# A change to a kernel

A Trainium2 kernel in raw Bass. Each change is traced through the code before it is run; then its result is given, and at the end why.

## The inputs

From the reference program:

~~~python
D_MODEL = 1024
BATCH = 1
SEQ = 1024
DEPTH = 2
CHUNK = 64
N_MIXERS = 2
EPS = 1e-6
RET_HEADS = 4
RET_QK_DIM = D_MODEL // RET_HEADS
RET_V_DIM = 2 * D_MODEL // RET_HEADS
RET_QK_WIDTH = RET_HEADS * RET_QK_DIM
RET_WIDTH = RET_HEADS * RET_V_DIM
ROPE_BASE = 10000.0
ATT_HEADS = 16
ATT_HEAD_DIM = 2 * D_MODEL // ATT_HEADS
ATT_WIDTH = ATT_HEADS * ATT_HEAD_DIM
LEFT_CHUNKS = 8
BAND = (LEFT_CHUNKS + 1) * CHUNK
MAX_REL = 2 * CHUNK
N_RET_LAYERS = (DEPTH + 1) // 2
N_ATT_LAYERS = DEPTH // 2
DEPTH_2 = 1
POOL_WINDOWS = (2, 4, 8, 16)
POOL_WIDTH = D_MODEL // 2
POOL_GROUP = POOL_WIDTH // len(POOL_WINDOWS)
N_HEADS = 8
QK_NOPE = 64
QK_ROPE = 32
QK_HEAD = QK_NOPE + QK_ROPE
V_HEAD = 64
ATTN_WIDTH = N_HEADS * V_HEAD
Q_LORA = D_MODEL // 4
KV_LORA = D_MODEL // 8
MIX_WIDTH = POOL_WIDTH + ATTN_WIDTH
IN_SPLITS = (POOL_WIDTH, POOL_WIDTH, Q_LORA, KV_LORA, QK_ROPE, ATTN_WIDTH)
IN_WIDTH = sum(IN_SPLITS)
ROPE_THETA = 10000.0
Q_BLOCK = 128
def setup_inputs(seed=0):
    out = dict(first_inputs(seed))
    for name, value in second_inputs(seed + 1).items():
        if name != "x":
            out[name + "_2"] = value
    return out
def setup_inputs(seed=0):
    import zlib
    import numpy as np
    out = dict(_drawn_inputs(seed))
    spreads = {}
    factors = {'att_q_g': 8.0,
     'att_k_g': 8.0,
     'att_rel_bias': 2.772,
     'ada_b_2': 6.256,
     'norm_g_2': 6.959,
     'pool_scale_2': 8.0,
     'g_q_lat_2': 8.0,
     'w_uq_2': 5.587,
     'g_kv_lat_2': 8.0,
     'g_qnorm_2': 8.0,
     'g_knorm_2': 8.0}
    for name, (base, spread) in spreads.items():
        noise = np.random.default_rng([zlib.crc32(name.encode()), seed]).standard_normal(out[name].shape)
        drawn = base * np.exp(spread * noise) if base else spread * noise
        out[name] = __import__('jax').numpy.asarray(drawn.astype(out[name].dtype))
    for name, factor in factors.items():
        out[name] = (out[name] * factor).astype(out[name].dtype)
    return out
~~~

## The kernel

This version passes the check below. Parts that the changes do not touch are left out, as marked.

~~~python
from contextlib import ExitStack
import math
import numpy as np
import concourse.bass as bass
from concourse import mybir
F32 = mybir.dt.float32
F32R = mybir.dt.float32r
I32 = mybir.dt.int32
ALU = mybir.AluOpType
ACT = mybir.ActivationFunctionType
AX = mybir.AxisListType
P = 128
D = 1024
S = 1024
NT = S // P
KD = D // P
EPS = 1e-6
NEG = -1e30
RING = 8
STAGE = 4
RET_GROUPS, RET_SLOTS = 4, 32
ATT_GROUPS, ATT_SLOTS = 4, 40
# ... lines 23 to 25 left out
MIX0 = ATT0 + ATT_GROUPS * ATT_SLOTS
SLOTS = MIX0 + MIX_SLOTS
ADA = KD + 1
PIECES = 6
# ... lines 30 to 32 left out
LH, LQK, LNOPE, LROPE, LV = 8, 96, 64, 32, 64
QLAT, KVLAT = 256, 128
LATW = QLAT + KVLAT + LROPE
HR = LROPE // 2
# ... lines 37 to 44 left out
def build_program(nc, t, stop_after=3):
    with ExitStack() as ctx:
# ... lines 47 to 62 left out
        slots_run = (ATT0, MIX0, SLOTS, SLOTS)[stop_after]
        b = {}
        w_hi = sb("w_hi", [P, RING, 512], F32R)
        w_lo = sb("w_lo", [P, RING, 512], F32R)
        stage = sb("stage", [P, STAGE, 512])
        ident = sb("ident", [P, P])
        ones = sb("ones", [P, 2])
        eps = sb("eps", [P, 1])
        ccol = sb("ccol", [P, 5, KD])
        gate = sb("gate", [P, D])
        st = sb("st", [P, 192])
        gains = sb("gains", [P, 16])
        qk_rows = sb("qk_rows", [P, 2, LROPE])
        ps = ctx.enter_context(nc.psum_tensor("ps", [P, 8, 512], F32))
        psf = ps[:, :, :].rearrange("p b n -> p (b n)")
        overlay("region_h", 64,
# ... lines 79 to 89 stand in the diff
                 ("r_tmp", [P, 512], F32), ("r_decay", [P, NT * P], F32), ("r_s", [P, 2, S], F32),
                 ("r_gn", [P, 512], F32), ("r_x", [P, 4, 512], F32),
                 1, ("cos", [P, S], F32), ("sin", [P, S], F32)],
                [48, ("ada_c", [P, ADA, 512], F32), 14, ("acc", [P, 3, 512], F32)],
                [4, ("a_q", [P, GH, S], F32), 4, ("a_k", [P, GH, S], F32), ("a_v", [P, NT, 512], F32),
                 ("a_g", [P, GH, S], F32), ("a_bias", [P, 2, BANDW], F32), ("a_p", [P, 3, BANDW], F32),
                 ("a_pT", [P, 2, BANDW], F32), ("a_o", [P, 512], F32), 0.5, ("a_sq", [P, S], F32)],
                [("a_ohi", [P, GH, S], F32R), 4, ("a_olo", [P, GH, S], F32R), 41, ("a_x", [P, 4, 512], F32)],
                [("l_lat", [P, NT, LATW], F32), ("l_u", [P, 4, PADW], F32), ("l_gp", [P, 4, S], F32),
                 ("l_sum", [P, 2, PADW], F32), ("l_ga", [P, 2, 512], F32), ("l_y", [P, 2, 512], F32),
                 ("l_pw", [P, 4, P], F32), ("l_edge", [P, 4, 2, 8], F32), ("l_e8", [P, 2, 8], F32)],
                [("l_q", [P, NT, LH * LQK], F32), ("l_k", [P, NT, LH * LQK], F32),
                 ("l_v", [P, NT, LH * LV], F32), ("l_tmp", [P, 2, S], F32),
                 ("l_qlhi", [P, 2, S], F32R), ("l_qllo", [P, 2, S], F32R), ("l_klhi", [P, S], F32R),
                 ("l_kllo", [P, S], F32R), ("cos2", [P, NT, HR], F32), ("sin2", [P, NT, HR], F32)],
# ... lines 105 to 111 stand in the diff
                           "r_gn", "r_x", "cos", "sin", "ada_c", "acc"))
        (a_q, a_k, a_v, a_g, a_bias, a_p, a_pT, a_o, a_ohi, a_olo, a_x, a_sq) = (
            b[n] for n in ("a_q", "a_k", "a_v", "a_g", "a_bias", "a_p", "a_pT", "a_o",
                           "a_ohi", "a_olo", "a_x", "a_sq"))
        (l_lat, l_u, l_gp, l_sum, l_ga, l_y, l_pw, l_edge, l_e8, l_q, l_k, l_v, l_tmp, l_qlhi, l_qllo,
         l_klhi, l_kllo, cos2, sin2, l_qT, l_kT, l_p, l_pT, l_sg, l_o, l_x, l_t) = (
            b[n] for n in ("l_lat", "l_u", "l_gp", "l_sum", "l_ga", "l_y", "l_pw", "l_edge", "l_e8", "l_q",
                           "l_k", "l_v", "l_tmp", "l_qlhi", "l_qllo", "l_klhi", "l_kllo", "cos2", "sin2",
                           "l_qT", "l_kT", "l_p", "l_pT", "l_sg", "l_o", "l_x", "l_t"))
        w_landed = [sem(f"w_landed{n}") for n in range(STAGE)]
# ... lines 122 to 125 left out
        ada_in = [sem(f"ada_in{n}") for n in range(PIECES)]
        c_ready = sem("c_ready")
        dve_init = sem("dve_init")
        mod_done = sem("mod_done")
        mod_copied = sem("mod_copied")
        mod_stored = sem("mod_stored")
        pos_in = sem("pos_in")
        res_copied = sem("res_copied")
        rope_chain = sem("rope_chain")
        rope_reduced = sem("rope_reduced")
# ... lines 136 to 139 left out
        n_gate = sem("n_gate")
# ... lines 141 to 150 left out
        bank_free = {l: sem(f"bank_free{l}") for l in "ram"}
# ... lines 152 to 194 left out
        l_chain = sem("l_chain")
# ... lines 196 to 212 left out
        l_upfree = sem("l_upfree")
# ... lines 214 to 227 left out
        l_sgin = sem("l_sgin")
        l_gated = sem("l_gated")
        l_hi = sem("l_hi")
        l_lo = sem("l_lo")
# ... lines 232 to 238 stand in the diff
            if h == LH - 1:
                return (l_k if k else l_q)[:, :, 0:P]
            flat = (l_kT if k else l_qT)[:, :] if h % 2 == 0 else b["turned_k" if k else "turned_q"][:, :]
            return flat.rearrange("p (m n) -> p m n", m=NT)
        def rope_parts(src, m):
            x = src[:, m].rearrange("p (h n) -> p h n", h=LH)
            return x[:, :, LNOPE:LNOPE + HR], x[:, :, LNOPE + HR:]
# ... lines 246 to 249 left out
            return (NT + 2) * h + 2 + i + ((i > 2) + (i > 4) if h + 1 < heads else 0)
        block = ctx.enter_context(nc.Block())
        @block.sync
        def _(sp):
# ... lines 254 to 261 stand in the diff
                    sp.dma_start(stage[:, n], t["w"][bass.ds(i * STAGE + n, 1)].rearrange(
                        "a p n -> (a p) n")).then_inc(w_landed[n], 16)
        @block.gpsimd
        def _(pool):
            pool.wait_ge(dve_init, 2)
            def stream(first, count):
                with pool.Fori(first // RING, (first + count) // RING) as i:
                    for n in range(RING):
                        pool.wait_ge(w_landed[n % STAGE], i * (16 * RING // STAGE) + 16 * (n // STAGE + 1))
                        pool.wait_ge(w_used, i * RING + n + 1)
                        pool.tensor_tensor(w_hi[:, n], stage[:, n % STAGE],
                                           ones[:, 0:1].to_broadcast([P, 512]), ALU.mult).then_inc(w_rounded, 1)
                        pool.wait_ge(w_rounded, i * RING + n + 1)
                        pool.tensor_tensor(w_lo[:, n], stage[:, n % STAGE], w_hi[:, n].bitcast(F32),
# ... lines 276 to 280 left out
            for m in range(NT):
# ... lines 282 to 286 left out
                chained(pool.tensor_tensor(x, x, st[:, 64 + m * LH:64 + (m + 1) * LH].unsqueeze(2)
                                           .to_broadcast([P, LH, LQK]), ALU.mult), 1)
                x1, x2 = rope_parts(l_k, m)
                (cos1, sin1), (cos2_, sin2_) = (
                    [qk_tables[:, 1, e, c, m].unsqueeze(1).to_broadcast([P, LH, HR]) for c in range(2)]
                    for e in range(2))
                pool.tensor_tensor(k_scratch[:, 0], x1, sin1, ALU.mult)
                chained(pool.tensor_tensor(k_scratch[:, 1], x2, sin2_, ALU.mult), 2)
                pool.tensor_tensor(x1, x1, cos1, ALU.mult)
                chained(pool.tensor_tensor(x2, x2, cos2_, ALU.mult), 3)
                pool.tensor_tensor(x1, x1, k_scratch[:, 1], ALU.subtract)
                chained(pool.tensor_tensor(x2, x2, k_scratch[:, 0], ALU.add), 4)
            pool.sem_inc(l_kdone, 1)
            stream(before_out, SLOTS - before_out)
        @block.tensor
        def _(pe):
            def product(out, a_hi_, a_lo_, b_hi_, b_lo_, first, last):
# ... lines 304 to 316 stand in the diff
                    elif k == KD - 1:
                        mm.then_inc(bank_done[l], 1)
            def tokens(slot0, l, wait_bank):
                for k in range(KD):
                    pe.wait_ge(w_split, slot0 + (k + 1))
                    for m in range(NT):
                        if k == 0:
                            wait_bank(m)
                        mm = product(ps[:, m], h_hi[:, k, m * P:(m + 1) * P],
                                     h_lo[:, k, m * P:(m + 1) * P], w_hi[:, k], w_lo[:, k],
                                     k == 0, k == KD - 1)
                        if m == NT - 1:
                            mm.then_inc(w_used, 1)
                        elif k == KD - 1:
                            mm.then_inc(bank_done[l], 1)
            def features(slot0, l, wait_bank):
                for k in range(KD):
                    pe.wait_ge(w_split, slot0 + (k + 1))
                    for m in range(4):
                        for a in range(2):
                            if k == 0:
                                wait_bank(2 * m + a)
                            mm = product(ps[:, 2 * m + a], w_hi[:, k, m * P:(m + 1) * P],
                                         w_lo[:, k, m * P:(m + 1) * P], h_hi[:, k, a * 512:(a + 1) * 512],
                                         h_lo[:, k, a * 512:(a + 1) * 512], k == 0, k == KD - 1)
                            if 2 * m + a == 7:
                                mm.then_inc(w_used, 1)
                            elif k == KD - 1:
                                mm.then_inc(bank_done[l], 1)
            def out_unit(l, u, o_hi, o_lo, tok, wait_free):
                wait_free(u)
                first_half = 4 * unit_of(l, u)[1]
                for k in range(4):
                    mm = product(ps[:, u % 4], o_hi[:, k, tok], o_lo[:, k, tok], w_hi[:, first_half + k],
                                 w_lo[:, first_half + k], k == 0, k == 3)
                    if k == 0 and u == (12 if l == "r" else 8):
                        mm.then_inc(w_used, 4)
                mm.then_inc(w_used, 4) if u == 15 else mm.then_inc(out_done[l], 1)
            def turn_norm(l, m):
                pe.wait_ge(n_xn, l * NT + m + 1)
                if l or m >= 2:
                    pe.wait_ge(n_lo, l * NT + m - 1)
                for k in range(KD):
# ... lines 360 to 372 stand in the diff
                pe.sem_inc(credited, FREE)
            pe.wait_ge(c_ready, 1)
# ... lines 375 to 384 stand in the diff
                w0, f0 = h * RET_SLOTS, h * (3 * NT)
                features(w0 + 8, "r", lambda n: pe.wait_ge(bank_free["r"], f0 + (n % 4 + 5)))
                tokens(w0 + 16, "r", lambda n: pe.wait_ge(bank_free["r"], f0 + (n + 9)))
                pe.wait_ge(bank_free["r"], f0 + 24)
                pe.wait_ge(r_rope, h + 1)
                def scores(i):
# ... lines 391 to 394 left out
                    for j in range(i + 1):
                        for k in range(2):
                            mm = pe.matmul(psf[:, (i % 2) * 1024 + j * P:][:, 0:P], r_k[:, k, j * P:(j + 1) * P],
                                           r_q[:, k, i * P:(i + 1) * P], start=(k == 0), stop=(k == 1))
                    mm.then_inc(r_sdone, 1)
                def values(i):
# ... lines 401 to 403 left out
                    for j in range(i + 1):
                        mm = pe.matmul(ps[:, 4 + i % 2], r_s[:, i % 2, j * P:(j + 1) * P], r_v[:, j],
                                       start=(j == 0), stop=(j == i))
                    mm.then_inc(r_odone, 1)
# ... lines 408 to 437 left out
                if not last:
                    pe.wait_ge(out_free["r"], h * 16 + 16 + FREE)
                    for m in range(NT):
                        token_tile(m, w0 + RET_SLOTS, "r",
                                   lambda m: m >= 4 and pe.wait_ge(bank_free["r"], f0 + (3 * NT + m - 3)))
# ... lines 443 to 449 left out
            def attention(g, last):
                w0, f0 = g * ATT_SLOTS + ATT0, g * (4 * NT)
                tokens(w0 + 8, "a", lambda n: pe.wait_ge(bank_free["a"], f0 + (n % 4 + 5)))
                tokens(w0 + 16, "a", lambda n: pe.wait_ge(bank_free["a"], f0 + (n + 9)))
                features(w0 + 24, "a", lambda n: pe.wait_ge(bank_free["a"], f0 + (n + 17)))
                pe.wait_ge(bank_free["a"], f0 + 32)
# ... lines 456 to 465 left out
                def scores(e):
# ... lines 467 to 472 left out
                    width = (i + 1) * P - lo
                    base = (e % 2) * 1024
                    for c in range(0, width, 512):
                        w = min(512, width - c)
                        mm = pe.matmul(psf[:, base + c:base + c + w], a_q[:, h, i * P:(i + 1) * P],
                                       a_k[:, h, lo + c:lo + c + w], start=True, stop=True)
                    mm.then_inc(a_sdone, 1)
# ... lines 480 to 486 left out
                def values(e):
# ... lines 488 to 492 left out
                    for c in range(n):
                        j = i + 1 - n + c
                        mm = pe.matmul(ps[:, 6 + i // 4, (i % 4) * P:(i % 4 + 1) * P],
                                       a_v[:, j, h * P:(h + 1) * P], a_pT[:, e % 2, c * P:(c + 1) * P],
                                       start=(c == 0), stop=(c == n - 1))
                    mm.then_inc(a_odone, 1)
# ... lines 499 to 518 left out
                if not last:
                    pe.wait_ge(out_free["a"], g * 16 + 16 + FREE)
                    for m in range(NT):
                        token_tile(m, w0 + ATT_SLOTS, "a",
                                   lambda m: m >= 4 and pe.wait_ge(bank_free["a"], f0 + (4 * NT + m - 3)))
            with pe.Fori(0, ATT_GROUPS - 1) as g:
                attention(g, False)
            attention(ATT_GROUPS - 1, True)
# ... lines 527 to 541 stand in the diff
            for n in range(3):
                pe.wait_ge(l_ylo, 2 * n + 2)
                for m in range(NT):
                    tr = pe.transpose(psf[:, n * 1024 + m * P:][:, 0:P], l_lat[:, m, n * P:(n + 1) * P],
# ... lines 546 to 549 left out
            pe.wait_ge(w_split, MIX0 + 40)
            for m in range(NT):
                if m >= 2:
                    pe.wait_ge(l_upfree, m - 1)
                bank, tok = 4 * (m % 2), slice(m * P, (m + 1) * P)
                for c in range(2):
                    for k in range(2):
                        product(ps[:, bank + c, 0:384], l_qlhi[:, k, tok], l_qllo[:, k, tok],
                                w_hi[:, 2 * c + k, 0:384], w_lo[:, 2 * c + k, 0:384], k == 0, k == 1)
                for c in range(2):
                    mm = product(ps[:, bank + 2 + c], l_klhi[:, tok], l_kllo[:, tok], w_hi[:, 4 + c],
                                 w_lo[:, 4 + c], True, True)
                mm.then_inc(w_used, 8) if m == NT - 1 else mm.then_inc(l_updone, 1)
            pe.wait_ge(l_upfree, NT)
# ... lines 564 to 573 left out
            def l_scores(e):
# ... lines 575 to 580 left out
                for c in range(2):
                    mm = pe.matmul(ps[:, 2 * (e % 2) + c].rearrange("p (m n) -> p m n", m=4), q[0:LQK, i],
                                   k[0:LQK, 4 * c:4 * c + 4], start=True, stop=True)
                mm.then_inc(l_sdone, 1)
            def l_turn(e):
                pe.wait_ge(l_prob, e + 1)
                pe.wait_ge(l_pevac, prob_unit(e, LH))
# ... lines 588 to 591 left out
            def l_values(e):
                h, i = divmod(e, NT)
                rows = slice(LV * (h % 2), LV * (h % 2) + LV)
                pe.wait_ge(l_pevac, prob_unit(e, LH) + 1)
                if h and i % 4 == 0:
                    pe.wait_ge(l_gated, 2 * h - 1 + i // 4)
                for n in range(NT):
                    mm = pe.matmul(ps[rows, 6 + i // 4, (i % 4) * P:(i % 4 + 1) * P],
                                   l_v[:, n, h * LV:(h + 1) * LV], l_pT[:, e % 2, n * P:(n + 1) * P],
                                   start=(n == 0), stop=(n == NT - 1))
                mm.then_inc(l_odone, 1)
# ... lines 603 to 616 left out
            pe.wait_ge(l_lo, 2 * LH)
            for a in range(2):
                for m in range(NT):
# ... lines 620 to 622 left out
                    for k in range(KD):
                        if m == 0:
                            pe.wait_ge(w_split, MIX0 + 40 + 8 * a + k + 1)
                        mm = product(ps[:, u % 4], h_hi[:, k, m * P:(m + 1) * P], h_lo[:, k, m * P:(m + 1) * P],
                                     w_hi[:, k], w_lo[:, k], k == 0, k == KD - 1)
                        if m == NT - 1:
                            mm.then_inc(w_used, 1)
                        elif k == KD - 1:
                            mm.then_inc(out_done["m"], 1)
        @block.scalar
        def _(act):
# ... lines 634 to 638 left out
            def norm_load(l, m):
                src = t["x"] if l == 0 else t["res"]
                act.dma_start(x_in[l][:, m % 3], src[m * P:(m + 1) * P, :]).then_inc(n_x[m % 3], 16)
            def norm_rows(l):
                act.dma_start(arow[l][:, :], t["mod"][6 * l + 2:6 * l + 4, :].rearrange("a n -> (a n)")
                              .partition_broadcast(P)).then_inc(n_rows, 16)
                act.dma_start(ngrow[l][:, :], t["norm_g"][l].partition_broadcast(P)).then_inc(n_rows, 16)
                act.dma_start(srow[l][:, :], t["mod"][6 * l:6 * l + 2, :].rearrange("a n -> (a n)")
                              .partition_broadcast(P)).then_inc(n_rows, 16)
            def norm_stats(l, m):
                e = l * NT + m
                act.wait_ge(n_x[m % 3], 16 * (l * (3, 3, 2)[m % 3] + m // 3 + 1))
                if e >= 2:
                    act.wait_ge(n_turned, e - 1)
                act.activation(xn[l][:, m % 2], x_in[l][:, m % 3], ACT.Square,
                               accum_out=st[:, m:m + 1]).then_inc(n_sq, 1)
                act.wait_ge(n_sq, e + 1)
# ... lines 656 to 664 stand in the diff
                        e = l * NT + m - 1
                        act.wait_ge(n_turned, e + 1)
                        act.activation(h_hi[:, :, (m - 1) * P:m * P],
                                       psf[:, (4 + 2 * ((m - 1) % 2)) * 512:][:, 0:D].rearrange(
                                           "p (k n) -> p k n", k=KD), ACT.Copy).then_inc(n_hi, 1)
                        if m + 2 < NT:
                            act.wait_ge(n_mul, e + 1)
                            norm_load(l, m + 2)
                    if m >= 2:
                        first_copy(m - 2)
            act.dma_start(ident[:, :], t["ident"]).then_inc(const_in, 16)
# ... lines 676 to 691 stand in the diff
            def residual_load(l, u):
                buf = r_x if l == "r" else a_x
                act.dma_start(buf[:, u % 4], unit_rows(l, u)).then_inc(res_in[l][u % 4], 16)
            def residual_units(l, i, units, meanwhile=None):
                buf = r_x if l == "r" else a_x
                units = list(units)
                for u in units:
                    act.wait_ge(out_ready[l], i * 16 + (u + 1) + FREE)
                    act.dma_start(unit_rows(l, u), buf[:, u % 4]).then_inc(res_out[l][u % 4], 16)
# ... lines 701 to 713 left out
            def retention_loads(h):
                act.wait_ge(w_used, h * RET_SLOTS + RING)
                act.wait_ge(r_lo, h * NT + FREE)
                act.wait_ge(out_ready["r"], h * 16 + FREE)
                act.dma_start(r_gn[:, :], t["ret_gn"][bass.ds(h, 1)].rearrange("a n -> (a n)")
                              .partition_broadcast(P)).then_inc(r_consts, 16)
                act.dma_start(r_decay[:, :], t["decay"][bass.ds(h, 1)].rearrange("a p n -> (a p) n"))\
                    .then_inc(r_consts, 16)
                ada_load(h * 3)
            def retention_values(h, m):
                wait_bank("r", h * RET_SLOTS, h * 21, 0, m)
                act.activation(r_v[:, m], ps[:, m % 4], ACT.Copy).then_inc(bank_free["r"], 1)
            def retention(h, last):
# ... lines 727 to 729 left out
                for n in range(8):
                    wait_bank("r", w0, d0, 1, n)
                    dst = (r_q if n < 4 else r_k)[:, (n // 2) % 2, (n % 2) * 512:(n % 2 + 1) * 512]
                    act.activation(dst, ps[:, n], ACT.Copy).then_inc(bank_free["r"], 1)
                act.wait_ge(m_acc, h * 3 + 2)
                ada_load(h * 3 + 2)
                for m in range(NT):
                    wait_bank("r", w0, d0, 2, m)
                    act.activation(r_g[:, m], ps[:, m], ACT.Silu).then_inc(bank_free["r"], 1)
# ... lines 739 to 750 left out
                for n in range(3):
                    act.wait_ge(m_row, h * 3 + (n + 1))
                    act.dma_start(t["mod"][bass.ds(h * 3 + (n + PIECES), 1)], acc[0:1, n]).then_inc(m_st, 16)
                for a in range(2):
# ... lines 755 to 763 left out
                    if a and last:
                        norm_rows(1)
                        for m in range(3):
                            norm_load(1, m)
                        residual_units("r", h, range(8, 16), lambda u: u == 12 and norm_stats(1, 0))
                    else:
                        residual_units("r", h, range(8 * a, 8 * a + 8))
                if not last:
# ... lines 772 to 785 stand in the diff
            for n in range(4):
                act.wait_ge(res_out["r"][n], 64 * RET_GROUPS + FREE)
            if stop_after < 1:
                return
# ... lines 790 to 797 left out
            def attention_values(g, m):
                wait_bank("a", g * ATT_SLOTS + ATT0, g * 28, 0, m)
                act.activation(a_v[:, m], ps[:, m % 4], ACT.Copy).then_inc(bank_free["a"], 1)
            def attention(g, last):
                w0, d0 = g * ATT_SLOTS + ATT0, g * 28
                for blk, dst in ((1, a_q), (2, a_k)):
                    for m in range(NT):
                        wait_bank("a", w0, d0, blk, m)
                        act.activation(dst[:, :, m * P:(m + 1) * P],
                                       ps[:, m].rearrange("p (h n) -> p h n", h=GH), ACT.Copy)\
                            .then_inc(bank_free["a"], 1)
# ... lines 809 to 812 left out
                for n in range(8):
                    wait_bank("a", w0, d0, 3, n)
                    act.activation(a_g[:, n // 2, (n % 2) * 512:(n % 2 + 1) * 512], ps[:, n],
                                   ACT.Silu).then_inc(bank_free["a"], 1)
# ... lines 817 to 819 left out
                def head_turned(h, k):
                    n = head_unit(h, k)
                    act.wait_ge(a_pdone, t0 + (n + 1))
                    bank = 6 if n == 1 else 4
# ... lines 824 to 886 left out
            def latents(m):
                wait_bank("m", MIX0, 0, 0, m)
                act.activation(l_lat[:, m], ps[:, m % 4, 0:LATW], ACT.Copy).then_inc(bank_free["m"], 1)
# ... lines 890 to 893 left out
            act.dma_start(cos2[:, :, :], t["inv2"].partition_broadcast(P)).then_inc(l_consts, 16)
            act.dma_start(qk_rows[:, 0], t["g_qnorm"][LNOPE:].partition_broadcast(P)).then_inc(l_consts, 16)
            act.dma_start(qk_rows[:, 1], t["g_knorm"][LNOPE:].partition_broadcast(P)).then_inc(l_consts, 16)
# ... lines 897 to 903 left out
            for n in range(8):
                wait_bank("m", MIX0, 0, 1, n)
                act.activation(l_u[:, n // 2, PAD + 512 * (n % 2):PAD + 512 * (n % 2) + 512], ps[:, n],
                               ACT.Copy).then_inc(bank_free["m"], 1)
            for n in range(8):
                wait_bank("m", MIX0, 0, 2, n)
                act.activation(l_gp[:, n // 2, (n % 2) * 512:(n % 2 + 1) * 512], ps[:, n],
                               ACT.Silu).then_inc(bank_free["m"], 1)
            for n in range(8):
                wait_bank("m", MIX0, 0, 3, n)
                if n >= 2:
                    act.wait_ge(l_gastored[n % 2], 16 * (n // 2))
                act.activation(l_ga[:, n % 2], ps[:, n], ACT.Silu).then_inc(bank_free["m"], 1)
                act.wait_ge(bank_free["m"], 24 + n + 1)
# ... lines 918 to 930 left out
            def roots(m):
                act.wait_ge(l_sums, 2 + m + 1)
                sums = qk_stats[:, :, m]
                act.activation(sums, sums, ACT.Sqrt, scale=1.0 / LQK, bias=eps[:, 0:1]).then_inc(l_roots, 1)
            for m in range(NT):
                bank = 4 * (m % 2)
                if m < NT - 1:
                    act.wait_ge(l_updone, m + 1)
                else:
                    act.wait_ge(w_used, MIX0 + 40 + RING)
                act.activation(l_q[:, m].rearrange("p (c n) -> p c n", c=2), ps[:, bank:bank + 2, 0:384],
                               ACT.Copy)
                kv = ps[:, bank + 2:bank + 4].rearrange("p c n -> p (c n)").rearrange(
                    "p (h n) -> p h n", h=LH)
                act.activation(l_k[:, m].rearrange("p (h n) -> p h n", h=LH)[:, :, 0:LNOPE],
                               kv[:, :, 0:LNOPE], ACT.Copy)
                act.activation(l_v[:, m].rearrange("p (h n) -> p h n", h=LH), kv[:, :, LNOPE:],
                               ACT.Copy).then_inc(l_upfree, 1)
# ... lines 949 to 954 stand in the diff
            roots(NT - 1)
            def gate_load(n):
                h, a = n // 2, n % 2
# ... lines 958 to 961 left out
            act.wait_ge(w_used, MIX0 + 40 + RING)
            gate_load(0)
            def l_head_turned(h, k):
                n = head_unit(h, k)
                act.wait_ge(l_pdone, n + 1)
                bank = 6 if n == 1 else 4
                act.activation(l_turned(h, k)[0:LQK], psf[0:LQK, bank * 512:bank * 512 + S].rearrange(
                    "p (m n) -> p m n", m=NT), ACT.Identity, scale=gains[0:LQK, 10 + k:11 + k]).then_inc(l_pevac, 1)
            def l_exps(e):
                h, i = divmod(e, NT)
                act.wait_ge(l_neg, e + 1)
                if e >= 3:
                    act.wait_ge(l_pdone, prob_unit(e - 3, LH) + 1)
# ... lines 975 to 977 left out
            def l_prob_turned(e):
                act.wait_ge(l_pdone, prob_unit(e, LH) + 1)
                if e >= 2:
                    act.wait_ge(l_odone, e - 1)
                act.activation(l_pT[:, e % 2], psf[:, 4 * 512:4 * 512 + S], ACT.Copy).then_inc(l_pevac, 1)
# ... lines 983 to 1006 left out
            for u in range(19):
# ... lines 1008 to 1011 left out
                if u < 16:
                    if u >= 4:
                        act.wait_ge(res_out["m"][u % 4], 16 * (u // 4))
                    act.dma_start(l_x[:, u % 4], t["res"][unit(u)]).then_inc(res_in["m"][u % 4], 16)
# ... lines 1016 to 1018 left out
        def _(dve):
            links = [0]
            def link(ins, chain, base=0):
                links[0] += 1
                ins.then_inc(chain, 1)
                dve.wait_ge(chain, base + links[0])
            dve.memset(eps[:, :], EPS).then_inc(dve_init, 1)
            dve.memset(ones[:, :], 1.0).then_inc(dve_init, 1)
# ... lines 1027 to 1030 left out
            link(dve.tensor_copy(ang, cos[:, :].bitcast(I32)), rope_chain)
            link(dve.tensor_scalar(ang, ang, gains[:, 2:3], None, ALU.mult), rope_chain)
            for table, quarter in ((sin, 0.0), (cos, 0.25)):
                link(dve.tensor_scalar(turns, ang, 1.0 / TWO_PI, quarter, ALU.mult, ALU.add), rope_chain)
                link(dve.tensor_scalar(turns, turns, MAGIC, MAGIC, ALU.add, ALU.subtract), rope_chain)
                link(dve.scalar_tensor_tensor(table[:, :], turns, -C1, ang, ALU.mult, ALU.add), rope_chain)
                link(dve.scalar_tensor_tensor(table[:, :], turns, -C2, table[:, :], ALU.mult, ALU.add),
                     rope_chain)
                link(dve.scalar_tensor_tensor(table[:, :], turns, -C3, table[:, :], ALU.mult, ALU.add),
                     rope_chain)
                link(dve.tensor_scalar(table[:, :], table[:, :], quarter * TWO_PI, math.pi, ALU.add, ALU.min),
# ... lines 1042 to 1052 stand in the diff
                                         ALU.mult).then_inc(n_arow, 1)
                dve.wait_ge(n_arow, l + 1)
                for m in range(NT + 1):
                    if m < NT:
                        e = l * NT + m
                        tile = xn[l][:, m % 2]
                        dve.wait_ge(n_root, e + 1)
                        dve.reciprocal(st[:, 8 + m:9 + m], st[:, 8 + m:9 + m]).then_inc(n_rr, 1)
                        dve.wait_ge(n_rr, e + 1)
                        dve.scalar_tensor_tensor(tile, x_in[l][:, m % 3], st[:, 8 + m:9 + m], arow[l][:, :],
# ... lines 1063 to 1068 stand in the diff
                        dve.wait_ge(n_hi, e + 1)
                        dve.tensor_tensor(h_lo[:, :, sl], psf[:, (4 + 2 * ((m - 1) % 2)) * 512:][:, 0:D]
                                          .rearrange("p (k n) -> p k n", k=KD), h_hi[:, :, sl].bitcast(F32),
                                          ALU.subtract).then_inc(n_lo, 1)
                dve.wait_ge(n_gate, 16 * (l + 1))
            norm_layer(0)
            def residual(l, i, units, tmp, chain, base):
                buf = r_x if l == "r" else a_x
                for u in units:
# ... lines 1078 to 1089 left out
                    dve.tensor_tensor(buf[:, u % 4], buf[:, u % 4], tmp, ALU.add).then_inc(out_ready[l], 1)
            RL = 1 + 3 * (KD - 1) + 5
            dve.wait_ge(rope_tables, 2)
            with dve.Fori(0, RET_GROUPS) as h:
                links[0] = 0
                base = h * RL
                def modulation(n):
                    dve.wait_ge(m_in, h * 48 + 16 * (n + 1))
                    for k in range(KD):
                        other = ada_c[:, KD] if k == 0 else acc[:, n]
                        ins = dve.scalar_tensor_tensor(acc[:, n], ada_c[:, k], cnext[:, k:k + 1], other,
# ... lines 1101 to 1113 left out
                dve.wait_ge(bank_free["r"], h * 24 + 16)
                for src in (r_q, r_k):
# ... lines 1116 to 1121 left out
                    ins = dve.tensor_tensor(second, second, r_s[:, 0], ALU.add)
# ... lines 1123 to 1128 left out
                for m in range(NT):
                    dve.wait_ge(bank_free["r"], h * 24 + (17 + m))
# ... lines 1131 to 1171 left out
            with dve.Fori(0, ATT_GROUPS) as g:
                links[0] = 0
                base = g * AL
                for blk, src in ((1, a_q), (2, a_k)):
                    dve.wait_ge(bank_free["a"], g * 32 + 8 * (blk + 1))
# ... lines 1177 to 1257 left out
            for n in range(4):
                dve.memset(l_u[:, n, 0:PAD], 0.0)
                dve.memset(l_u[:, n, PAD + S:PADW], 0.0).then_inc(l_pads, 1)
# ... lines 1261 to 1276 left out
            dve.wait_ge(bank_free["m"], 8)
            for n, (lo, width) in enumerate(((0, QLAT), (QLAT, KVLAT))):
                part = l_lat[:, :, lo:lo + width]
                sq = l_tmp[:, :, :].rearrange("p a n -> p (a n)")[:, 0:NT * width].rearrange(
                    "p (m n) -> p m n", m=NT)
                link(dve.tensor_tensor(sq, part, part, ALU.mult), l_chain)
                dve.tensor_reduce(st[:, 8 * n:8 * n + 8], sq, AX.X, ALU.add).then_inc(l_sums, 1)
# ... lines 1284 to 1291 left out
            for n, window in enumerate(POOLS):
                dve.wait_ge(bank_free["m"], 8 + 2 * n + 2)
# ... lines 1294 to 1331 left out
            def heads(x):
                return x[:, :, :].rearrange("p m (h n) -> p m h n", h=LH)
            dve.wait_ge(l_ydone, 8)
            dve.wait_ge(l_tables, 2)
            for n in range(2):
                for e in range(2):
                    row = qk_rows[:, n, e * HR:(e + 1) * HR].unsqueeze(1).to_broadcast([P, NT, HR])
                    for c, table in enumerate((cos2, sin2)):
                        dve.tensor_tensor(qk_tables[:, n, e, c], table[:, :, :], row, ALU.mult)
            link(dve.tensor_scalar(gains[:, 10:11], gains[:, 10:11], LQK ** -0.5, None, ALU.mult), l_chain)
            dve.tensor_copy(heads(l_k)[:, :, :, LNOPE:], l_lat[:, :, QLAT + KVLAT:].unsqueeze(2)
# ... lines 1343 to 1353 stand in the diff
            def q_rope(m):
                dve.wait_ge(l_roots, m + 2)
                dve.reciprocal(qk_stats[:, :, m], qk_stats[:, :, m]).then_inc(l_rr, 1)
                x1, x2 = rope_parts(l_q, m)
                (cos1, sin1), (cos2_, sin2_) = (
                    [qk_tables[:, 0, e, c, m].unsqueeze(1).to_broadcast([P, LH, HR]) for c in range(2)]
                    for e in range(2))
                t1, t2 = (l_tmp[:, 0, LH * LQK + a * P:][:, 0:P].rearrange("p (h n) -> p h n", h=LH)
                          for a in range(2))
                dve.tensor_tensor(t1, x1, sin1, ALU.mult)
                link(dve.tensor_tensor(t2, x2, sin2_, ALU.mult), l_chain)
                dve.tensor_tensor(x1, x1, cos1, ALU.mult)
                link(dve.tensor_tensor(x2, x2, cos2_, ALU.mult), l_chain)
                dve.tensor_tensor(x1, x1, t2, ALU.subtract)
                dve.tensor_tensor(x2, x2, t1, ALU.add).then_inc(l_qdone, 1)
# ... lines 1369 to 1374 left out
            def l_maxima(e):
                h, i = divmod(e, NT)
                dve.wait_ge(l_sdone, e + 1)
                dve.tensor_reduce(st[:, 128 + e % 4:129 + e % 4], psf[:, (e % 2) * 1024:(e % 2) * 1024 + S],
                                  AX.X, ALU.max).then_inc(l_max, 1)
                dve.wait_ge(l_max, e + 1)
                dve.tensor_scalar(st[:, 132 + e % 4:133 + e % 4], st[:, 128 + e % 4:129 + e % 4],
                                  qk_stats[:, 0, i, h:h + 1], -1.0, ALU.mult, ALU.mult).then_inc(l_neg, 1)
# ... lines 1383 to 1395 left out
            def l_low(h, a):
                rows, sl = slice(LV * (h % 2), LV * (h % 2) + LV), slice(a * 512, (a + 1) * 512)
                dve.wait_ge(l_hi, 2 * h + a + 1)
                dve.tensor_tensor(h_lo[rows, 4 + h // 2, sl], l_o[rows, :],
                                  h_hi[rows, 4 + h // 2, sl].bitcast(F32), ALU.subtract).then_inc(l_lo, 1)
# ... lines 1401 to 1416 left out
            for u in range(16):
                if u % 8 == 7:
                    dve.wait_ge(w_used, MIX0 + 40 + u + 1 + RING)
# ... lines 1420 to 1427 left out
                dve.tensor_tensor(l_x[:, u % 4], l_x[:, u % 4], l_t[:, :], ALU.add).then_inc(out_ready["m"], 1)
# ... lines 1429 to 1500 left out
def kernel(**inputs):
# ... lines 1502 to 1508 left out
    t["res"] = nc.dram_tensor("res", (S, D), F32, kind="Internal").ap()
    t["mod"] = nc.dram_tensor("mod", (18, 512), F32, kind="Internal").ap()
# ... lines 1511 to 1515 left out
~~~

## The check

Each version is built for the chip and then run in the instruction-level simulator with its race detector on. The run must end, and the outputs must be finite and agree with the reference within bounds. A version can fail by a data race, a semaphore race, a deadlock, NaN or inf, wrong values, a read of memory that it has not written, or a refusal by the build. The simulator fills memory that was never written with NaN and refuses most reads of bytes that still belong to an earlier tile. The race detector takes semaphore waits and drains, with what follows from them, as order. Queue order serves between TensorE's matmuls and transposes, except in the row-tile case below; on another engine it does not order a compute instruction's write after an earlier compute instruction's read, whatever the distance. It also counts as data races, when nothing orders them, two engines on one PSUM bank and 32-partition quadrant, reads included; two matmuls from different row tiles of one tiling mode into one bank and quadrant; and two Pool instructions in which different Q7 cores both read or both write the same 16 partitions, the cores being counted from each operand's start partition. A wait on an engine's compute instruction covers its earlier compute instructions. Most reads of SBUF or PSUM bytes last written under another tensor's name are refused, padding included.

## Change 1, to the kernel above

~~~diff
--- before.py
+++ after.py
@@ -79,11 +79,11 @@
                 [("ada_a", [P, 3, ADA, 512], F32)],
                 [("h_hi", [P, KD, S], F32R), ("h_lo", [P, KD, S], F32R)],
                 [24, ("k_scratch", [P, 2, LH, HR], F32), 3, ("turned_q", [P, S], F32),
-                 20, ("k_squares", [P, 2, S], F32), ("turned_k", [P, S], F32)])
+                 12, ("q_squares", [P, 2, S], F32), ("k_squares", [P, 2, S], F32), ("turned_k", [P, S], F32)])
         norm = [("x_in", [P, 3, D]), ("xn", [P, 2, D]), ("arow", [P, D]), ("srow", [P, D]), ("ngrow", [P, D])]
         overlay("region_w", 97,
                 [(f"{n}0", shape, F32) for n, shape in norm]
-                + [("ada_b", [P, 3, ADA, 512], F32), ("mod_row", [1, 512], F32)],
+                + [("ada_b", [P, 3, ADA, 512], F32)],
                 [40] + [(f"{n}2", shape, F32) for n, shape in norm],
                 [("r_q", [P, 2, S], F32), ("r_k", [P, 2, S], F32), ("r_g", [P, NT, 512], F32),
                  ("r_v", [P, NT, 512], F32), ("r_ohi", [P, 4, 512], F32R), ("r_olo", [P, 4, 512], F32R),
@@ -105,7 +105,7 @@
                 [64, ("l_qT", [P, S], F32), ("l_kT", [P, S], F32), ("l_p", [P, 3, S], F32),
                  ("l_pT", [P, 2, S], F32), ("l_sg", [P, 512], F32), ("l_o", [P, 512], F32)],
                 [64, ("l_x", [P, 4, 512], F32), ("l_t", [P, 512], F32)])
-        ada_a, ada_b, mod_row, h_hi, h_lo = (b[n] for n in ("ada_a", "ada_b", "mod_row", "h_hi", "h_lo"))
+        ada_a, ada_b, h_hi, h_lo = (b[n] for n in ("ada_a", "ada_b", "h_hi", "h_lo"))
         x_in, xn, arow, srow, ngrow = ([b[f"{n}{l}"] for l in (0, 0, 2)] for n, _ in norm)
         (r_q, r_k, r_v, r_g, r_ohi, r_olo, r_tmp, r_decay, r_s, r_gn, r_x, cos, sin, ada_c, acc) = (
             b[n] for n in ("r_q", "r_k", "r_v", "r_g", "r_ohi", "r_olo", "r_tmp", "r_decay", "r_s",
@@ -232,7 +232,7 @@
         def unit_of(l, u):
             return (4 * (u // 8) + u % 4, (u // 4) % 2) if l == "r" else (u % 8, u // 8)
         qk_tables = b["turned_k"][:, :].rearrange("p (s e c m n) -> p s e c m n", s=2, e=2, c=2, m=NT)
-        k_squares = [b["k_squares"][:, n, 0:LH * LQK] for n in range(2)]
+        q_squares, k_squares = ([b[f"{x}_squares"][:, n, 0:LH * LQK] for n in range(2)] for x in "qk")
         k_scratch = b["k_scratch"]
         qk_stats = st[:, 0:2 * NT * LH].rearrange("p (s m h) -> p s m h", s=2, m=NT)
         def l_turned(h, k):
@@ -254,8 +254,8 @@
             for n in range(PIECES):
                 buf = ada_a[:, n] if n < 3 else ada_b[:, n - 3]
                 sp.dma_start(buf, t["ada"][n]).then_inc(ada_in[n], 16)
-            for n in range(STAGE):
-                sp.dma_start(stage[:, n], t["w"][n]).then_inc(w_landed[n], 16)
+                if 0 < n <= STAGE:
+                    sp.dma_start(stage[:, n - 1], t["w"][n - 1]).then_inc(w_landed[n - 1], 16)
             with sp.Fori(1, slots_run // STAGE) as i:
                 for n in range(STAGE):
                     sp.wait_ge(w_split, i * STAGE + (n + 1 - STAGE))
@@ -304,13 +304,13 @@
                 pe.matmul(out, a_hi_, b_hi_, start=first, stop=False)
                 pe.matmul(out, a_hi_, b_lo_, start=False, stop=False)
                 return pe.matmul(out, a_lo_, b_hi_, start=False, stop=last)
-            def token_tile(m, slot0, l, wait_bank):
+            def token_tile(m, slot0, l, wait_bank, width=512):
                 wait_bank(m)
                 for k in range(KD):
                     if m == 0:
                         pe.wait_ge(w_split, slot0 + (k + 1))
-                    mm = product(ps[:, m % 4], h_hi[:, k, m * P:(m + 1) * P],
-                                 h_lo[:, k, m * P:(m + 1) * P], w_hi[:, k], w_lo[:, k],
+                    mm = product(ps[:, m % 4, 0:width], h_hi[:, k, m * P:(m + 1) * P],
+                                 h_lo[:, k, m * P:(m + 1) * P], w_hi[:, k, 0:width], w_lo[:, k, 0:width],
                                  k == 0, k == KD - 1)
                     if m == NT - 1:
                         mm.then_inc(w_used, 1)
@@ -360,13 +360,16 @@
                     tr = pe.transpose(psf[:, (4 + 2 * (m % 2)) * 512 + k * P:][:, 0:P],
                                       xn[l][:, m % 2, k * P:(k + 1) * P], ident[:, :])
                 tr.then_inc(n_turned, 1)
-            def norm_and_first(l, slot0, loop):
+            def norm_and_first(l, slot0, loop, width=512):
                 turn_norm(l, 0)
                 for m in range(NT):
                     if m + 1 < NT:
                         turn_norm(l, m + 1)
                     pe.wait_ge(n_lo, l * NT + m + 1)
-                    token_tile(m, slot0, loop, lambda m: m >= 4 and pe.wait_ge(bank_free[loop], m - 3))
+                    if l == 0 and m == 2:
+                        pe.wait_ge(mod_copied, PIECES)
+                    token_tile(m, slot0, loop, lambda m: m >= 4 and pe.wait_ge(bank_free[loop], m - 3),
+                               width)
             pe.sem_inc(w_used, RING)
             for credited in (out_free["r"], out_free["a"], out_ready["r"], out_ready["a"], r_lo, r_sq, a_max,
                              a_lo, *res_out["r"], *res_out["a"]):
@@ -375,10 +378,12 @@
             pe.wait_ge(dve_init, 2)
             for n in range(PIECES):
                 pe.wait_ge(ada_in[n], 16)
-                buf = ada_a[:, n] if n < 3 else ada_b[:, n - 3]
+                if n >= 4:
+                    pe.wait_ge(mod_copied, n - 1)
+                buf, bank = ada_a[:, n] if n < 3 else ada_b[:, n - 3], n if n < 4 else n - 2
                 for k in range(KD):
-                    pe.matmul(ps[0:1, n], ccol[:, 0, k:k + 1], buf[:, k], start=(k == 0), stop=False)
-                pe.matmul(ps[0:1, n], ones[:, 0:1], buf[:, KD], start=False, stop=True).then_inc(mod_done, 1)
+                    pe.matmul(ps[0:1, bank], ccol[:, 0, k:k + 1], buf[:, k], start=(k == 0), stop=False)
+                pe.matmul(ps[0:1, bank], ones[:, 0:1], buf[:, KD], start=False, stop=True).then_inc(mod_done, 1)
             pe.wait_ge(const_in, 16 * 3)
             norm_and_first(0, 0, "r")
             def retention(h, last):
@@ -527,15 +532,15 @@
             if stop_after < 2:
                 return
             pe.wait_ge(out_free["a"], ATT_GROUPS * 16 + FREE)
-            norm_and_first(2, MIX0, "m")
+            norm_and_first(2, MIX0, "m", LATW)
             features(MIX0 + 8, "m", lambda n: pe.wait_ge(bank_free["m"], n % 4 + 5))
             features(MIX0 + 16, "m", lambda n: pe.wait_ge(bank_free["m"], n + 9))
             features(MIX0 + 24, "m", lambda n: pe.wait_ge(bank_free["m"], n + 17))
-            pe.wait_ge(bank_free["m"], 32)
             pe.wait_ge(l_consts, 16 * 6)
             for n in range(4):
                 pe.wait_ge(l_diff, n + 1)
                 for a in range(2):
+                    pe.wait_ge(bank_free["m"], 24 + 2 * n + a + 1)
                     pe.matmul(ps[:, 2 * n + a], l_pw[:, n], l_u[:, n, PAD + 512 * a:PAD + 512 * a + 512],
                               start=True, stop=True).then_inc(l_ydone, 1)
             pe.wait_ge(l_latok, 2)
@@ -656,9 +661,19 @@
                 act.activation(st[:, 8 + m:9 + m], st[:, m:m + 1], ACT.Sqrt, scale=1.0 / D,
                                bias=eps[:, 0:1]).then_inc(n_root, 1)
             def norm_layer(l, done, first_copy):
-                act.dma_start(gate[:, :], t["mod"][6 * l + 4:6 * l + 6, :].rearrange("a n -> (a n)")
-                              .partition_broadcast(P)).then_inc(n_gate, 16)
+                def gate_row():
+                    act.dma_start(gate[:, :], t["mod"][6 * l + 4:6 * l + 6, :].rearrange("a n -> (a n)")
+                                  .partition_broadcast(P)).then_inc(n_gate, 16)
+                if l:
+                    gate_row()
                 for m in range(NT + 2):
+                    if l == 0 and m == 2:
+                        act.wait_ge(mod_copied, 6)
+                        act.dma_start(t["mod"][4:6, :].rearrange("a n -> (a n)").unsqueeze(0), gate[0:1, :])\
+                           .then_inc(mod_stored, 16)
+                    if l == 0 and m == 4:
+                        act.wait_ge(mod_stored, 48)
+                        gate_row()
                     if done <= m < NT:
                         norm_stats(l, m)
                     if 1 <= m <= NT:
@@ -676,16 +691,21 @@
             act.dma_start(ccol[:, :, :], t["cond"]).then_inc(const_in, 16)
             act.dma_start(gains[:, :], t["gains"]).then_inc(const_in, 16)
             act.dma_start(cos[:, :].bitcast(I32), t["pos"].partition_broadcast(P)).then_inc(pos_in, 16)
-            act.dma_start(t["res"], t["x"]).then_inc(res_copied, 16)
             act.wait_ge(const_in, 48)
             act.activation(ccol[:, :, :], ccol[:, :, :], ACT.Silu).then_inc(c_ready, 1)
             act.wait_ge(rope_reduced, 1)
             act.activation(sin[:, :], sin[:, :], ACT.Sin).then_inc(rope_tables, 1)
             act.wait_ge(rope_reduced, 2)
             act.activation(cos[:, :], cos[:, :], ACT.Sin).then_inc(rope_tables, 1)
-            for n in range(PIECES):
-                act.wait_ge(mod_copied, n + 1)
-                act.dma_start(t["mod"][n:n + 1, :], mod_row[:, :]).then_inc(mod_stored, 16)
+            for m in range(3):
+                norm_load(0, m)
+            norm_stats(0, 0)
+            for n, row in enumerate((srow[0], arow[0])):
+                act.wait_ge(mod_copied, 2 * n + 2)
+                act.dma_start(t["mod"][2 * n:2 * n + 2, :].rearrange("a n -> (a n)").unsqueeze(0), row[0:1, :])\
+                   .then_inc(mod_stored, 16)
+            act.wait_ge(mod_stored, 32)
+            norm_rows(0)
             def unit_rows(l, u):
                 m, half = unit_of(l, u)
                 return t["res"][m * P:(m + 1) * P, half * 512:(half + 1) * 512]
@@ -772,14 +792,10 @@
                     retention_loads(h + 1)
                     for m in range(NT):
                         retention_values(h + 1, m)
+            norm_layer(0, 1, lambda m: retention_values(0, m))
+            act.dma_start(t["res"], t["x"]).then_inc(res_copied, 16)
+            retention_loads(0)
             act.wait_ge(res_copied, 16)
-            act.wait_ge(mod_stored, 16 * 6)
-            act.wait_ge(rope_reduced, 2)
-            norm_rows(0)
-            for m in range(3):
-                norm_load(0, m)
-            retention_loads(0)
-            norm_layer(0, 0, lambda m: retention_values(0, m))
             with act.Fori(0, RET_GROUPS - 1) as h:
                 retention(h, False)
             retention(RET_GROUPS - 1, True)
@@ -949,6 +965,7 @@
                 act.wait_ge(l_upfree, m + 1)
                 if m >= 2:
                     act.wait_ge(l_sums, 2 + m - 1)
+                act.activation(q_squares[m % 2], l_q[:, m], ACT.Square)
                 act.activation(k_squares[m % 2], l_k[:, m], ACT.Square).then_inc(l_sq, 1)
                 if m:
                     roots(m - 1)
@@ -1042,11 +1059,12 @@
                      rope_chain)
                 dve.tensor_scalar(table[:, :], table[:, :], -math.pi, None, ALU.max).then_inc(rope_reduced, 1)
             link(dve.tensor_scalar(gains[:, 0:1], gains[:, 0:1], P ** -0.5, None, ALU.mult), rope_chain)
-            for n in range(PIECES):
+            def modulation_row(n):
+                row, bank = (srow[0], arow[0], gate)[n // 2], n if n < 4 else n - 2
                 dve.wait_ge(mod_done, n + 1)
-                if n:
-                    dve.wait_ge(mod_stored, 16 * n)
-                dve.tensor_copy(mod_row[:, :], ps[0:1, n]).then_inc(mod_copied, 1)
+                dve.tensor_copy(row[0:1, (n % 2) * 512:(n % 2 + 1) * 512], ps[0:1, bank]).then_inc(mod_copied, 1)
+            for n in range(4):
+                modulation_row(n)
             def norm_layer(l):
                 dve.wait_ge(n_rows, 48 * (l + 1))
                 dve.scalar_tensor_tensor(arow[l][:, :], arow[l][:, :], 1.0, ngrow[l][:, :], ALU.add,
@@ -1063,6 +1081,9 @@
                                                  ALU.mult, ALU.mult).then_inc(n_mul, 1)
                         dve.wait_ge(n_mul, e + 1)
                         dve.tensor_tensor(tile, tile, srow[l][:, :], ALU.add).then_inc(n_xn, 1)
+                    if l == 0 and m == 0:
+                        modulation_row(4)
+                        modulation_row(5)
                     if m:
                         e = l * NT + m - 1
                         sl = slice((m - 1) * P, m * P)
@@ -1343,11 +1364,9 @@
                             .to_broadcast([P, NT, LH, LROPE])).then_inc(l_rcopied, 1)
             dve.wait_ge(l_rcopied, 1)
             def qk_sums(m):
-                dve.wait_ge(l_upfree, m + 1)
-                sq = l_tmp[:, 0, 0:LH * LQK]
-                link(dve.tensor_tensor(sq, l_q[:, m], l_q[:, m], ALU.mult), l_chain)
-                dve.tensor_reduce(qk_stats[:, 0, m], sq.rearrange("p (h n) -> p h n", h=LH), AX.X, ALU.add)
                 dve.wait_ge(l_sq, m + 1)
+                dve.tensor_reduce(qk_stats[:, 0, m], q_squares[m % 2].rearrange("p (h n) -> p h n", h=LH), AX.X,
+                                  ALU.add)
                 dve.tensor_reduce(qk_stats[:, 1, m], k_squares[m % 2].rearrange("p (h n) -> p h n", h=LH), AX.X,
                                   ALU.add).then_inc(l_sums, 1)
                 dve.wait_ge(l_sums, 2 + m + 1)
~~~

### Trace

1. The diff, hunk by hunk.
 - Region_h: the gap 20 becomes 12 and `q_squares` [P,2,S] is added. Region_w loses `mod_row`, and the name unpack follows.
 - `q_squares, k_squares` become views of 768 columns each.
 - SP issues the stage loads between the ada pieces.
 - `token_tile` and `norm_and_first` take a `width`. PE waits `mod_copied` 6 at m == 2.
 - Modulation pieces 4 and 5 move to banks 2 and 3.
 - Norm 2 runs at width LATW. The `bank_free["m"]` 32 wait becomes one wait per bank.
 - ACT: the gate row is stored and loaded inside `norm_layer(0)`, norm loads and stats come earlier, and the `res` copy comes later.
 - ACT writes `q_squares`. DVE copies the modulation rows into `srow[0]`, `arow[0]` and `gate`. `qk_sums` reads `q_squares`.

2. SP. For n = 1..4 it loads stage n-1, so slots 0..3 are each loaded once with `w_landed[n-1]` += 16. This closes.

3. Modulation banks. Pieces 0..3 use banks 0..3. Piece 4 goes to bank 2 after `mod_copied` >= 3 (row 2 copied), and piece 5 to bank 3 after >= 4. Transposes use banks 4..7. Tiles 0 and 1 use banks 0 and 1, copied already. Tile 2 waits for `mod_copied` 6. ACT's first `retention_values(0, 0)` comes at m = 2, after its own `mod_copied` 6 wait. No bank is shared unordered.

4. Can that order deadlock? DVE copies rows 0..3. ACT stores both pairs, waits `mod_stored` 32 and issues the three row loads, giving `n_rows` 48. DVE finishes tile 0 and then needs `mod_done` 5 and 6, which PE posts before any norm work. ACT at m = 1 needs `n_turned` 1 and `n_mul` 1, both reachable. At m = 2 it needs `mod_copied` 6, which DVE reaches without `n_hi`. At m = 4 it needs `mod_stored` 48. DVE's `n_gate` 16 comes after its loop. No cycle.

5. Memory of the rows. `srow[0:1]` and `arow[0:1]` are stored after `mod_copied` 2 and 4, and are overwritten by `norm_rows(0)` only after both stores land (32 = two full increments). Mod rows 0:2, 2:4 and 4:6 match srow, arow and gate. The gate is reloaded only after its store, at 48. Each store reads one partition of 1024 floats. The early `norm_load(0, ...)` still stands after `act.wait_ge(rope_reduced, 2)`, so rope scratch lying in that region would be done.

6. Does `ada_b` meet the early r_v writes? Region_w in KiB: x_in 0-12, xn 12-20, arow 20-24, srow 24-28, ngrow 28-32, ada_b 32-86. r_v is 32-48. Its first write follows `mod_copied` 6, so every ada_b read is complete. `retention_loads(0)` is later still. `res` is copied before `res_copied` 16 and before any printed residual use. Closed.

7. Norm 2 width: LATW = 256 + 128 + 32 = 416. `latents` reads `ps[:, m % 4, 0:LATW]`, exactly what is written. Closed.

8. Pool projection: bank 2n+a waits 24 + 2n + a + 1, and ACT's fourth block raises the count to 24 + bank + 1 when that bank is copied. n=0,a=0 gives 25; n=3,a=1 gives 32. Once all are issued the old threshold has been passed. Closed.

9. Region_h with `q_squares`. The unit is KiB: h_hi and h_lo are 32 each and fill 64. k_scratch is 24-25, the gap of 3 leads to 28, turned_q is 28-32, the gap of 12 leads to 44, q_squares is 44-52, k_squares 52-60 and turned_k 60-64. The space fits exactly.

10. What do 44-52 hold under h_lo? h_lo starts at 32 with 4 KiB per k, so 44-48 is `h_lo[:, 3]` and 48-52 is `h_lo[:, 4]`. k_squares covered only k = 5 and 6, turned_k k = 7. `l_low` writes `h_lo[rows, 4 + h // 2, sl]`, so attention fills chunks 4..7. The final product reads `h_lo[:, k, m * P:(m + 1) * P]` for k in 0..7, so chunks 0..3 are the 512 pool features.

11. Could chunk 3 be written after the squares, making the reuse safe? The split lines are left out, but printed lines bound them. PE waits `l_ylo` 2, 4, 6 before reusing banks 0..5, and up-projection m = 1 writes banks 4..7, so y chunk 3 in banks 6 and 7 must be gone by then. Its sources die as well. In the l_lat list, l_gp starts a little past 29 and ends a little past 45, while l_k is 24-48 and DVE fills its rope columns before `qk_sums`. l_y lies around 57-62, inside l_v (48-64), which ACT overwrites during the up-projection. So the pool result has to be in h_hi/h_lo chunks 0..3 before the later squares.

12. Trips of the new write `act.activation(q_squares[m % 2], l_q[:, m], ACT.Square)`. m = 0 writes 44-47 (768 floats = 3 KiB), m = 1 writes 48-51, m = 2, 4 and 6 write 44-47 again, and m = 3, 5 and 7 write 48-51. m = 6 follows `l_upfree` 7, hence after l_v tiles 0..6 were written over l_y. `h_lo[:, 3, 0:768]` is therefore last written as `q_squares`. The half at 48-51 is chunk 4, rewritten later by `l_low` for heads 0 and 1, so only chunk 3 is lost.

13. Is the overwrite a race first? ACT's squares follow `l_upfree`, behind `l_updone`, behind PE waits on the evacuated banks, so an order with the chunk 3 writer is expected. Slot reuse is ordered too: at m >= 2 ACT waits `l_sums` m + 1, which qk_sums(m-2) posts after reading both squares. DVE reads them after `l_sq` m + 1, and that increment on the k square covers the preceding q square.

14. Consequence. The last loop, at m = 0, k = 3, loads `h_lo[:, 3, 0:128]`, whose bytes carry squares written under `q_squares`. The check refuses such a read. Without the refusal the pool low parts would be replaced by squares of q, giving wrong values.

15. Ranking: the chunk 3 overlap is met on every schedule, at the output projection. The modulation, gate and bank changes all closed. The forecast is a refused read of bytes that belong to another tensor. The remaining doubt is the unprinted placement of the pool split.

Verdict before the run: it reads memory that it has not written, or goes out of bounds (chance of passing: 7 in 100).

### Result

The version read memory that it had not written, or went out of bounds.

~~~text
RuntimeError: Attempt to read data for sbuf tensor h_lo (id: 19) accessed memory that's potentially conflicting with
  - q_squares (line 48, 
~~~

## Trying a fix

Steps 10 and 12 found this fault: the refused read of `h_lo` conflicts with `q_squares`, placed by the gap 12 across chunks 3 and 4. The message is cut after line 48. The squares need 8 KiB in chunks rewritten later; `h_hi` chunks 4 and 5 are unused there.

~~~diff
--- before.py
+++ after.py
@@ -79,6 +79,6 @@
                 [("ada_a", [P, 3, ADA, 512], F32)],
                 [("h_hi", [P, KD, S], F32R), ("h_lo", [P, KD, S], F32R)],
-                [24, ("k_scratch", [P, 2, LH, HR], F32), 3, ("turned_q", [P, S], F32),
-                 12, ("q_squares", [P, 2, S], F32), ("k_squares", [P, 2, S], F32), ("turned_k", [P, S], F32)])
+                [16, ("q_squares", [P, 2, S], F32), ("k_scratch", [P, 2, LH, HR], F32), 3,
+                 ("turned_q", [P, S], F32), 20, ("k_squares", [P, 2, S], F32), ("turned_k", [P, S], F32)])
         norm = [("x_in", [P, 3, D]), ("xn", [P, 2, D]), ("arow", [P, D]), ("srow", [P, D]), ("ngrow", [P, D])]
         overlay("region_w", 97,
~~~

The total stays 64 KiB: 16 + 8 + 1 + 3 + 4 + 20 + 8 + 4, and every older tensor keeps its place. `q_squares` covers `h_hi` chunks 4 and 5, last read by the feature products, ahead of `l_updone`; heads 0 to 3 likely rewrite both chunks whole before the output product. Chunks 0 to 3 stay intact. The remaining risk is an unprinted use of bytes 16 to 24 KiB, or a fault elsewhere that the refusal hid. Chance of passing: 88 in 100.

The patched version passed the check.

The patched version passed, so the new offsets cure the overlap. No order was added, and the squares on ACT and every other hunk of the change stay. The run does not prove those hunks one by one, and the patched version was not run on a chip. That attention rewrites `h_hi` chunks 4 and 5 rests on left-out lines, as the forecast's "likely" says. No other printed place had to be mended for this check.

## Why change 1 failed

The check's rule on bytes last written under another tensor's name decides the case. Before the change, the gap of 20 KiB after `turned_q` kept scratch off chunk 3 of `h_lo`; the tensors behind it covered chunks 5 to 7, which `l_low` rewrites before the output product. If chunk 3 is written before the squares, as step 11 infers from the printed lines, a chip would be harmed too: squares of q would replace the low parts of the pool features in chunk 3 for tokens 0 to 767 and give wrong sums (not run).

The trace in hindsight. The forecast was right. Steps 9, 10 and 12 decided it and hold when recounted. Steps 11 and 13 rested on left-out lines for the writer of chunk 3, inferred from `l_ylo` and the reused banks; step 5 assumed where the rope scratch lies. The first result shows that `h_lo` was read over bytes written under `q_squares`; it names neither the chunk nor the instruction. The patched version, which differs in this layout alone, passes with the modulation, bank and gate changes in place, so the doubts left on them did not matter to this check.

To carry over. When a scratch tensor is laid over part of a long-lived buffer, turn its offset into the buffer's chunk indices and check that every covered chunk is dead then and rewritten before its next read.
